# A change to a kernel

A Trainium2 kernel in Tile. Each change is traced through the code before it is run; then its result is given, and at the end why.

## The inputs

From the reference program:

~~~python
D_MODEL = 2048
BATCH = 1
SEQ = 512
DEPTH = 1
HEAD_DIM = 128
D_MIX = D_MODEL
FOX_HEADS = 8
NSA_HEADS = 8
NSA_KV_HEADS = 2
NSA_GROUP = NSA_HEADS // NSA_KV_HEADS
CMP_LEN = 32
CMP_STRIDE = 16
CMP_HIDDEN = 2 * HEAD_DIM
SLC_LEN = 64
SLC_TOPK = 16
WINDOW = 512
Q_BLOCK = 128
D_FF = ((8 * D_MODEL // 3 + 255) // 256) * 256
ROPE_THETA = 10000.0
NORM_EPS = 1e-6
MASK_VALUE = -1e30
SEL_BONUS = 1e6
D_IN = (3 * FOX_HEADS * HEAD_DIM + FOX_HEADS + NSA_HEADS * HEAD_DIM
        + 6 * NSA_KV_HEADS * HEAD_DIM + 3 * NSA_HEADS)
kernel_name = "hymba_fox_nsa_adaln_block"
_drawn_inputs = setup_inputs
def setup_inputs(seed: int = 0) -> dict:
    key = jax.random.key(seed)
    ks = jax.random.split(key, 24)
    f32 = jnp.float32
    nrm = lambda k, shape, s: jax.random.normal(k, shape, f32) * s
    L = DEPTH
    x = jax.random.normal(ks[0], (BATCH, SEQ, D_MODEL), f32)
    c = jax.random.normal(ks[1], (BATCH, D_MODEL), f32)
    offset = jax.random.randint(ks[2], (BATCH, 1), 0, 1024, dtype=jnp.int32)
    positions = offset + jnp.arange(SEQ, dtype=jnp.int32)[None, :]
    return {
        "x": x,
        "c": c,
        "positions": positions,
        "w_ada": nrm(ks[3], (L, D_MODEL, 6 * D_MODEL), 0.5 * D_MODEL ** -0.5),
        "b_ada": nrm(ks[4], (L, 6 * D_MODEL), 0.02),
        "norm_attn": 1.0 + nrm(ks[5], (L, D_MODEL), 0.02),
        "norm_ffn": 1.0 + nrm(ks[6], (L, D_MODEL), 0.02),
        "w_in": nrm(ks[7], (L, D_MODEL, D_IN), D_MODEL ** -0.5),
        "b_fgate": 2.0 + nrm(ks[8], (L, FOX_HEADS), 0.5),
        "cmp_pos": nrm(ks[9], (L, CMP_LEN, HEAD_DIM), 0.02),
        "w_kc1": nrm(ks[10], (L, CMP_LEN * HEAD_DIM, CMP_HIDDEN), (CMP_LEN * HEAD_DIM) ** -0.5),
        "w_kc2": nrm(ks[11], (L, CMP_HIDDEN, HEAD_DIM), CMP_HIDDEN ** -0.5),
        "w_vc1": nrm(ks[12], (L, CMP_LEN * HEAD_DIM, CMP_HIDDEN), (CMP_LEN * HEAD_DIM) ** -0.5),
        "w_vc2": nrm(ks[13], (L, CMP_HIDDEN, HEAD_DIM), CMP_HIDDEN ** -0.5),
        "beta_fox": 1.0 + nrm(ks[14], (L, FOX_HEADS * HEAD_DIM), 0.02),
        "beta_nsa": 1.0 + nrm(ks[15], (L, NSA_HEADS * HEAD_DIM), 0.02),
        "w_out": nrm(ks[16], (L, D_MIX, D_MODEL), D_MIX ** -0.5),
        "w_gate": nrm(ks[17], (L, D_MODEL, D_FF), D_MODEL ** -0.5),
        "w_up": nrm(ks[18], (L, D_MODEL, D_FF), D_MODEL ** -0.5),
        "w_down": nrm(ks[19], (L, D_FF, D_MODEL), D_FF ** -0.5),
        "final_norm": 1.0 + nrm(ks[20], (D_MODEL,), 0.02),
    }
def setup_inputs(seed=0):
    import zlib
    import numpy as np
    out = dict(_drawn_inputs(seed))
    spreads = {}
    factors = {'norm_attn': 8.0,
     'norm_ffn': 8.0,
     'cmp_pos': 8.0,
     'beta_fox': 8.0,
     'beta_nsa': 8.0,
     'final_norm': 2.878}
    for name, (base, spread) in spreads.items():
        noise = np.random.default_rng([zlib.crc32(name.encode()), seed]).standard_normal(out[name].shape)
        drawn = base * np.exp(spread * noise) if base else spread * noise
        out[name] = __import__('jax').numpy.asarray(drawn.astype(out[name].dtype))
    for name, factor in factors.items():
        out[name] = (out[name] * factor).astype(out[name].dtype)
    return out
~~~

## The kernel

This version passes the check below. Parts that the changes do not touch are left out, as marked.

~~~python
from contextlib import ExitStack
import numpy as np
import concourse.bass as bass
import concourse.tile as tile
from concourse import mybir
from concourse._compat import with_exitstack
F32 = mybir.dt.float32
F32R = mybir.dt.float32r
I32 = mybir.dt.int32
AF = mybir.ActivationFunctionType
OP = mybir.AluOpType
AX = mybir.AxisListType
P = 128
T = 512
NT = T // P
D = 2048
ND = D // P
DFF = 5632
HD = 128
FH = 8
NH = 8
EPS = 1e-6
# ... lines 23 to 29 stand in the diff
NCMP = 31
C_QF, C_KF, C_VF, C_FL = 0, 1024, 2048, 3072
C_QN, C_KC, C_VC = 3080, 4104, 4360
C_KS, C_VS, C_KW, C_VW, C_GN = 4616, 4872, 5128, 5384, 5640
D_IN = 5664
MAGIC = 12582912.0
TWO_PI = 6.283185307179586
PI_C = 3.1415925
GC = 0.7978845608028654
K_ID, K_FRQ, K_NEG, K_ONE = 0, 128, 129, 257
K_TRI, K_CM, K_CN = 258, 770, 898
K_ALL = 1026
def _constants():
    c = np.zeros((P, K_ALL), np.float32)
    i = np.arange(P)
    c[:, K_ID:K_ID + P] = np.eye(P, dtype=np.float32)
    c[:, K_ONE] = 1.0
# ... lines 47 to 52 left out
    q = np.arange(NT)[None, :, None] * P + i[:, None, None]
# ... lines 54 to 58 left out
def _pi_parts():
    out, rest = [], TWO_PI
    for _ in range(3):
        e = 2.0 ** (np.floor(np.log2(rest)) - 7)
        v = np.floor(rest / e) * e
        out.append(float(v))
        rest -= v
    out.append(float(np.float32(rest)))
    return out
@with_exitstack
def hymba_block(ctx: ExitStack, tc: tile.TileContext, x, c, positions, w_ada, b_ada, norm_attn,
# ... lines 70 to 73 left out
    w_ada, w_in, w_out = w_ada[0], w_in[0], w_out[0]
    w_gate, w_up, w_down = w_gate[0], w_up[0], w_down[0]
    w_kc1, w_kc2, w_vc1, w_vc2 = w_kc1[0], w_kc2[0], w_vc1[0], w_vc2[0]
    def pool(stack, name, bufs=1, **kw):
        return stack.enter_context(tc.tile_pool(name=name, bufs=bufs, **kw))
    con = pool(ctx, "con")
    aw = ExitStack()
    act = pool(aw, "act")
    wts = pool(aw, "wts")
# ... lines 83 to 86 left out
    def uid(s):
        n_uid[0] += 1
        return f"{s}_{n_uid[0]}"
    SETS = {"mm": 4, "s": 3, "o": 1}
    BANKS_A = ["mm"] * 4
    BANKS_B = ["s", "s", "s", "o"]
    ctx.enter_context(tc.manual_schedule(engines={mybir.EngineType.SP}))
    def bank(tag, shape=(P, T)):
        return ps.tile(list(shape), F32, tag=tag, name=uid("ps" + tag), bufs=SETS[tag])
    def split_ap(t):
        return t.bitcast(F32)
    cs = con.tile([P, K_TRI], F32, name="cs")
    nc.sync.dma_start(cs, cst[:, 0:K_TRI])
    ident = cs[:, K_ID:K_ID + P]
    one_col = cs[:, K_ONE:K_ONE + 1]
    md = ExitStack()
    mid = pool(md, "mid")
    st = ExitStack()
    early = pool(st, "early")
    st.enter_context(tc.manual_schedule())
    crow = early.tile([ND, P], F32, name="crow")
# ... lines 108 to 117 stand in the diff
    nc.gpsimd.dma_start(rows1[112:128], norm_ffn.rearrange("o (r p) -> (o r) p", p=P))
    rows2 = early.tile([64, P], F32, name="rows2")
    nc.gpsimd.dma_start(rows2[0:8], beta_fox.rearrange("o (r p) -> (o r) p", p=P))
    nc.gpsimd.dma_start(rows2[8:16], beta_nsa.rearrange("o (r p) -> (o r) p", p=P))
    nc.gpsimd.dma_start(rows2[16:32], final_norm.rearrange("(r p) -> r p", p=P))
    nc.gpsimd.dma_start(rows2[32:64], cmp_pos[0])
    posi = early.tile([P, T], I32, name="posi")
    nc.gpsimd.dma_start(posi, positions.to_broadcast([P, T]))
    bfg = con.tile([P, FH], F32, name="bfg")
    nc.gpsimd.dma_start(bfg, b_fgate.to_broadcast([P, FH]))
    sl = con.tile([P, ND], F32, name="sl")
    se = con.tile([P, ND], F32, name="se")
    b = bank("o")
    nc.tensor.transpose(b[:, 0:ND], crow, ident[0:ND, 0:ND])
    crow = b[:, 0:ND]
    nc.scalar.activation(se, crow, AF.Exp, scale=-1.0)
    nc.vector.tensor_scalar(se, se, 1.0, None, op0=OP.add)
    nc.vector.reciprocal(se, se)
    nc.vector.tensor_tensor(sl, crow, se, op=OP.mult)
    def rstd_of(ssum, n, name):
        v = con.tile([P, NT], F32, name=name)
        r = con.tile([P, NT], F32, name=name + "r")
        s = con.tile([P, NT], F32, name=name + "s")
        nc.vector.tensor_scalar(v, ssum, 1.0 / n, EPS, op0=OP.mult, op1=OP.add)
        nc.scalar.activation(s, v, AF.Sqrt)
        nc.vector.tensor_scalar(v, v, -0.5, None, op0=OP.mult)
        nc.vector.reciprocal(r, s)
        nc.vector.tensor_tensor(s, r, r, op=OP.mult)
        nc.vector.tensor_tensor(s, s, v, op=OP.mult)
        nc.vector.scalar_tensor_tensor(r, s, 1.5, r, op0=OP.add, op1=OP.mult)
        return r
    def rows_of(r, tag, s):
        b = bank(tag)
        for t in range(NT):
            nc.tensor.matmul(b[:, t * P:(t + 1) * P], r[:, t:t + 1].to_broadcast([P, P]), ident,
# ... lines 153 to 178 stand in the diff
    nc.vector.tensor_copy(vec[:, 0:P], b[:, 0:P])
    b = bank("s")
    nc.tensor.transpose(b[:, 0:64], rows2, ident[0:64, 0:64])
    nc.vector.tensor_copy(vec[:, P:], b[:, 0:64])
    b_mod = vec[:, 0:96]
    n_attn, n_ffn = vec[:, 96:112], vec[:, 112:128]
# ... lines 185 to 191 stand in the diff
        return fetch_w(parts, ct, nk, extra, src, width, bufs)()
    def fetch_w(parts, ct, nk=2, extra=None, src=None, width=T, bufs=3):
        pl = src or wts
        wr = pl.tile([P, nk, width], F32, tag="wr", name=uid("wr"), bufs=bufs)
        w = 0
        for part, n in parts:
            nc.sync.dma_start(wr[:, :, w:w + n], part(ct * nk * P, nk))
            w += n
        held = []
        def high():
            n_split[0] += 1
            if spare and n_split[0] % 3 == 0:
                both = spare[0].tile([P, 2, nk, width], F32R, tag="wx", name=uid("wx"), bufs=1)
                wh, wl = both[:, 0], both[:, 1]
            else:
                wh = pl.tile([P, nk, width], F32R, tag="wh", name=uid("wh"), bufs=2)
                wl = pl.tile([P, nk, width], F32R, tag="wl", name=uid("wl"), bufs=2)
            todo = [(slice(0, w), wr[:, :, 0:w])]
            if extra is not None:
                e = extra[:, ct * nk:(ct + 1) * nk, :]
                todo.append((slice(w, w + e.shape[2]), e))
            held.extend((wh, wl, todo))
            for sc, v in todo:
                nc.scalar.copy(wh[:, :, sc], v)
# ... lines 216 to 220 left out
        def halves():
# ... lines 222 to 227 left out
        def high_now():
            early_high.append(1)
            high()
        halves.high = high_now
        return halves
    def cols(wd, c0, n):
        def f(r0, nk):
            return wd[r0:r0 + nk * P, c0:c0 + n].rearrange("(k p) n -> p k n", p=P)
        return (f, n)
    def cols2(wd, c0, step, cnt, n):
        return [cols(wd, c0 + i * step, n) for i in range(cnt)]
    def mm_ws(dst, wh, wl, k, w0, ah, al, first, last):
        w = slice(w0, w0 + P)
        nc.tensor.matmul(dst, wh[:, k, w], ah, start=first, stop=False)
        nc.tensor.matmul(dst, wh[:, k, w], al, start=False, stop=False)
        nc.tensor.matmul(dst, wl[:, k, w], ah, start=False, stop=last)
    def mm_as(dst, wh, wl, ah, al, first, last, **kw):
        nc.tensor.matmul(dst, ah, wh, start=first, stop=False, **kw)
        nc.tensor.matmul(dst, al, wh, start=False, stop=False, **kw)
        nc.tensor.matmul(dst, ah, wl, start=False, stop=last, **kw)
    def gemm(parts, a, nchunk, outs, extra=None, order=None, n_ada=0, n_cmp=0, n_att=0, k0=0, k1=None,
             hook=None, start=0, first=()):
        order = list(range(nchunk)) if order is None else order
        for ct in range(k0 // 2, (nchunk if k1 is None else k1) // 2):
            i = ct - k0 // 2
            wh, wl = first[i]() if i < len(first) else load_w(parts, order[2 * ct] // 2, extra=extra)
# ... lines 254 to 262 left out
            if hook is not None:
# ... lines 264 to 267 left out
    def bank_pieces(out):
        kind, w0, n, b = out
        def ws(wh, wl, k, ahl, first, last):
            mm_ws(b, wh, wl, k, w0, *ahl, first, last)
        def tok(t):
            ts = slice(t * P, (t + 1) * P)
            def f(wh, wl, k, ahl, first, last):
                ah, al = ahl[0][:, ts], ahl[1][:, ts]
                if kind == "as":
                    mm_as(b[t][:, 0:n], wh[:, k, w0:w0 + n], wl[:, k, w0:w0 + n], ah, al, first, last)
                else:
                    pick = [v[:, k, 0:3 * P].rearrange("p (a b) -> p a b", b=P)[:, 0::2, :]
                            if kind == "as02" else v[:, k, w0:w0 + n] for v in (wh, wl)]
                    mm_as(b[t // 2][:, t % 2, :], pick[0], pick[1], ah, al,
                          first and t % 2 == 0, last, skip_group_check=True)
            return f
        return [ws] if kind == "ws" else [tok(t) for t in range(NT)]
    class Attention:
        def __init__(self):
            self.queue, self.wait, self.pv, self.credit = [], [], None, 0.0
        def step(self):
            if self.pv is not None:
                self.pv()
                self.pv = None
            if len(self.wait) >= LAG or (self.wait and not self.queue):
                it = self.wait.pop(0)
                it[1]()
                self.pv = it[2]
            if self.queue:
                it = self.queue.pop(0)
                it[0]()
                self.wait.append(it)
        def busy(self):
            return bool(self.queue or self.wait or self.pv)
        def run(self, n):
            self.credit += n
            while self.credit >= 1:
                self.credit -= 1
                if self.busy():
                    self.step()
        def drain(self):
            while self.busy():
                self.step()
    att = Attention()
    side_ada, side_cmp = [], []
    def pump(side, n):
        while n and side:
# ... lines 315 to 317 left out
            except StopIteration:
                side.pop(0)
    def ada_block(pl, sec, j, width=512, nj=2):
        acc = pl.tile([P, width], F32, tag="acc", name=uid("acc"), bufs=1)
        c0 = sec * D + j * width
        src = w_ada[:, c0:c0 + width].rearrange("(q p) n -> p q n", p=P)
        n = width // P
        for q0 in range(0, ND, nj):
            wr = wts.tile([P, nj, width], F32, tag="wr", name=uid("ad"), bufs=3)
            nc.sync.dma_start(wr, src[:, q0:q0 + nj, :])
            for q in range(nj):
                s = sl[:, q0 + q:q0 + q + 1]
                if q0 + q == 0:
                    nc.vector.tensor_scalar(acc, wr[:, q, :], s, None, op0=OP.mult)
                else:
                    nc.vector.scalar_tensor_tensor(acc, wr[:, q, :], s, acc, op0=OP.mult, op1=OP.add)
            yield
        b = bank("s")
        for i in range(n):
            nc.tensor.matmul(b[:, i:i + 1], acc[:, i * P:(i + 1) * P], one_col, start=True, stop=True,
                             skip_group_check=True)
        m0 = sec * ND + j * n
        nc.vector.tensor_tensor(mod[:, m0:m0 + n], b[:, 0:n], b_mod[:, m0:m0 + n], op=OP.add)
    a_vec = con.tile([P, 2, ND], F32, name="a_vec")
    def scale_vec(which, i0, n):
        s0 = (1 if which == 0 else 4) * ND + i0
        nv = n_attn if which == 0 else n_ffn
        nc.vector.scalar_tensor_tensor(a_vec[:, which, i0:i0 + n], mod[:, s0:s0 + n], 1.0,
                                       nv[:, i0:i0 + n], op0=OP.add, op1=OP.mult)
    def act_tile(name, i):
        h = act.tile([P, T], F32R, tag="ah", name=uid(name + "h"), bufs=ND)
# ... lines 349 to 362 stand in the diff
        nc.vector.tensor_tensor(l, t, split_ap(h), op=OP.subtract)
        u.append((h, l))
    cosT = sinT = None
    def tables():
        nonlocal cosT, sinT
        cosT = mid.tile([P, T], F32, tag="cos", name="cosT")
        sinT = mid.tile([P, T], F32, tag="sin", name="sinT")
        ang = posi.bitcast(F32)
        nc.scalar.copy(ang, posi)
        nc.vector.tensor_scalar(ang, ang, cs[:, K_FRQ:K_FRQ + 1], None, op0=OP.mult)
        yield
        for dst, turn in ((sinT, 0.0), (cosT, 0.25)):
            kk = mid.tile([P, T], F32, tag="wx", name=uid("kk"))
            nc.vector.tensor_scalar(kk, ang, 1.0 / TWO_PI, turn, op0=OP.mult, op1=OP.add)
            yield
            nc.vector.tensor_scalar(kk, kk, MAGIC, None, op0=OP.add)
            yield
            nc.vector.tensor_scalar(kk, kk, MAGIC, None, op0=OP.subtract)
            yield
            cur = ang
            for pc in _pi_parts():
                nc.vector.scalar_tensor_tensor(dst, kk, -pc, cur, op0=OP.mult, op1=OP.add)
                cur = dst
                yield
            if turn:
                nc.vector.tensor_scalar(dst, dst, TWO_PI / 4, None, op0=OP.add)
                yield
            nc.vector.tensor_scalar(dst, dst, PI_C, -PI_C, op0=OP.min, op1=OP.max)
            yield
        for dst in (sinT, cosT):
            nc.scalar.activation(dst, dst, AF.Sin)
    S0 = [bank(t) for t in BANKS_B]
    S1 = [bank("mm") for _ in range(3)]
# ... lines 396 to 399 left out
    NJ = ND // 2
    HJ = NJ // 2
    def w_pairs(j):
        s1 = fetch_w(p_s1, j, src=early, width=3 * P, bufs=2)
        if j < HJ:
            return [fetch_w(p_qn, j), s1]
        i = 2 * (j - HJ)
# ... lines 407 to 409 left out
    def units(w, pr, outs, n):
        return [unit(w, k, 2 * pr + k, n, m, outs) for k in range(2) for m in range(len(outs))]
    def keep_half():
        nonlocal part
        part = mid.tile([P, 4, T], F32, tag="wx", name="part")
        for m in range(4):
            if m % 2:
                nc.vector.tensor_copy(part[:, m, :], S0[m])
            else:
                nc.scalar.copy(part[:, m, :], S0[m])
        S0[:] = [bank(t) for t in BANKS_B]
    xsp = dram.tile([ND, P, T], F32, name="xsp")
    SLOTS = 8 * NJ
    def due(step, what):
        for n in range(7, SLOTS, 8):
            if step == n + (LAGS0 if n == 7 else LAGS)[what]:
# ... lines 426 to 446 stand in the diff
        if i < 3 and 1 <= j - (r < 7) < NJ and i < len(fetched[j - (r < 7)]):
            fetched[j - (r < 7)][i].high()
        if j == 1 and r < 2:
            fetched[0][r].high()
        i = AT.get(r, 3) if j < NJ else AT_END.get(r, 3)
        if 1 < j <= NJ and i < len(fetched[j - 1]):
            w = fetched[j - 1][i]()
            halves.setdefault(j - 1, []).append(w)
            pr = 2 * (j - 1 - HJ) + i // 2
# ... lines 456 to 497 stand in the diff
            for k2, sec in ((0, 1), (1, 0)):
                m0 = sec * ND + 2 * jj
                nc.vector.tensor_tensor(mod[:, m0:m0 + 2], sums[jj][:, 2 * k2:2 * k2 + 2], b_mod[:, m0:m0 + 2],
                                        op=OP.add)
            scale_vec(0, jj * 2, 2)
            pend = [modulate(i) for i in (2 * jj, 2 * jj + 1)]
            if jj == 0:
                halves[0] = [fetched[0][0]()]
        n = due(step, 2)
        if n is not None:
            for p in pend:
                modulate_low(*p)
            jj = n // 8
            if jj == 0:
                halves[0].append(fetched[0][1]())
            if jj < HJ:
                todo += units(halves[jj][0], jj, S0, ND // 2) + units(halves[jj][1], jj, S1, ND)
            if jj == HJ - 1:
                todo.append(keep_half)
        n = due(step, 3 if step < SLOTS else 2)
        if n is not None and n // 8 >= HJ:
            todo += units(halves[n // 8][1], n // 8, S1, ND)
# ... lines 520 to 534 stand in the diff
    pb = pool(at, "pb")
    ca = pa.tile([P, K_ALL - K_CM], F32, name="ca")
    cmask, cneg = ca[:, 0:P], ca[:, P:]
    def sc_tile(name):
        return pa.tile([P, T], F32, tag="sc", name=uid(name), bufs=5)
    def pair(tag, bufs, name, shape=(P, T)):
        return (pa.tile(list(shape), F32R, tag=tag + "h", name=uid(name + "h"), bufs=bufs),
                pa.tile(list(shape), F32R, tag=tag + "l", name=uid(name + "l"), bufs=bufs))
    def roped(src, dst, scale, ct, snt, n):
        sw = sc_tile("sw")[:, 0:n]
        r = sc_tile("r")[:, 0:n]
        nc.scalar.activation(sw[0:64], src[64:128], AF.Copy, scale=scale)
        nc.scalar.activation(sw[64:128], src[0:64], AF.Copy, scale=scale)
        nc.vector.scalar_tensor_tensor(r, src, scale, ct, op0=OP.mult, op1=OP.mult)
        nc.gpsimd.tensor_tensor(sw, sw, snt, op=OP.mult)
        nc.gpsimd.tensor_tensor(r, r, sw, op=OP.add)
        h, l = dst
        nc.scalar.copy(h, r)
        nc.vector.tensor_tensor(l, r, split_ap(h), op=OP.subtract)
    def evac_pair(src, dst, scale=None):
        h, l = dst
        if scale is None:
            nc.scalar.copy(h, src)
            nc.vector.tensor_tensor(l, src, split_ap(h), op=OP.subtract)
        else:
            nc.scalar.activation(h, src, AF.Copy, scale=scale)
            nc.vector.scalar_tensor_tensor(l, src, scale, split_ap(h), op0=OP.mult, op1=OP.subtract)
# ... lines 562 to 566 left out
    def v_tiles():
        return (pb.tile([P, NT, 256], F32R, tag="vh", name=uid("vh"), bufs=2),
                pb.tile([P, NT, 256], F32R, tag="vl", name=uid("vl"), bufs=2))
    def v_banks():
        return [bank("mm", (P, 2, 256)) for _ in range(2)]
# ... lines 572 to 582 left out
    def compress(which, w1, w2d):
        hb = bank("s", (P, 256))
        for s in range(2):
            if s == 0:
                both = mid.tile([P, 2, 16, 64], F32R, tag="wx", name=uid("cA"))
                A = both[:, 0], both[:, 1]
            else:
                A = [pb.tile([P, 3 * NT + 1, P], F32R, tag="pt" + c, name=uid("cA"), bufs=1)
                     .rearrange("p a b -> p (a b)")[:, 0:1024].rearrange("p (l b) -> p l b", b=64) for c in "hl"]
            for g in range(2):
                raw = q_tmp("cr").rearrange("p (l b) -> p l b", b=32)
                nc.vector.tensor_tensor(
                    raw, S0[2 * which + g].rearrange("p (b l) -> p l b", l=16),
                    posT[:, 16 * s:16 * s + 16].unsqueeze(2).to_broadcast([P, 16, 32]), op=OP.add)
# ... lines 597 to 616 left out
        nc.scalar.copy(g1, hb[0:63])
        nc.vector.tensor_tensor(g2, g1, g1, op=OP.mult)
        nc.vector.tensor_scalar(g2, g2, 0.044715 * GC, GC, op0=OP.mult, op1=OP.add)
        nc.vector.tensor_tensor(g2, g2, g1, op=OP.mult)
        nc.scalar.activation(g2, g2, AF.Tanh)
        nc.vector.tensor_scalar(g2, g2, 1.0, 0.5, op0=OP.add, op1=OP.mult)
        nc.vector.tensor_tensor(g2, g1, g2, op=OP.mult)
        yield
        b = bank("s", (P, 2, 64))
        for m in range(2):
            nc.tensor.transpose(b[:, m, 0:63], g2[:, m * P:(m + 1) * P], ident[0:63, 0:63])
            nc.vector.tensor_copy(ht[:, m, :, 0:NCMP], b[:, m].rearrange("p (g b) -> p g b", b=32)[:, :, 0:NCMP])
        yield
        if which == 0:
            b = bank("s", (P, 2, 32))
# ... lines 632 to 636 left out
            nc.scalar.copy(sw[0:64], b[64:128])
            nc.scalar.copy(sw[64:128], b[0:64])
            for g in range(2):
                nc.vector.tensor_tensor(kr[:, g, 0:NCMP], b[:, g, 0:NCMP], cosT[:, 31::16], op=OP.mult)
                nc.vector.tensor_tensor(sw[:, g, 0:NCMP], sw[:, g, 0:NCMP], sinT[:, 31::16], op=OP.mult)
                nc.vector.tensor_tensor(kr[:, g, 0:NCMP], kr[:, g, 0:NCMP], sw[:, g, 0:NCMP], op=OP.add)
            nc.scalar.copy(kch, kr)
            nc.vector.tensor_tensor(kcl, kr, split_ap(kch), op=OP.subtract)
        else:
            for g in range(2):
                b = bank("s", (P, P))
                for m in range(2):
                    hr = pa.tile([P, 4, 32], F32, tag="hr", name=uid("hr"), bufs=1)
                    nc.vector.tensor_copy(hr, ht[:, m, g:g + 1, :].to_broadcast([P, 4, 32]))
# ... lines 651 to 654 left out
    def z_qn(g, nxt, **kw):
        Z = [bank("mm") for _ in range(4)]
        gemm([cols(w_in, C_QN + 512 * g, 512)], u, ND, [("ws", i * P, P, Z[i]) for i in range(4)], **kw)
        w = nxt()
        if g == 0:
            for i in range(4):
                nc.vector.tensor_tensor(part[:, i, :], part[:, i, :], Z[i], op=OP.add)
# ... lines 662 to 669 left out
    w_v0 = z_qn(0, lambda: ahead(p_v0, extra=wsm), k0=ND // 2, start=ND // 2, first=z_first)
    nc.sync.dma_start(ca, cst[:, K_CM:])
    side_cmp.append(compress(0, w_kc1, w_kc2))
    side_cmp.append(compress(1, w_vc1, w_vc2))
    bks = [bank("mm", (P, 288)) for _ in range(NT)]
    gemm(p_v0, u, ND, [("as", 0, 288, bks)], extra=wsm, n_cmp=7, first=w_v0)
# ... lines 676 to 679 left out
    zsm = pa.tile([P, NT, 32], F32, name="zsm")
    vn = {0: v_tiles()}
    for t in range(NT):
        nc.scalar.copy(zsm[:, t, :], bks[t][:, 256:288])
        evac_pair(bks[t][:, 0:256], (vn[0][0][:, t, :], vn[0][1][:, t, :]))
    lf = pa.tile([P, NT, 8], F32, name="lf")
    la = pa.tile([P, NT, 8], F32, name="la")
    lb = pa.tile([P, NT, 8], F32, name="lb")
    nc.vector.tensor_tensor(lf, zsm[:, :, 0:8], bfg[:, None, :].to_broadcast([P, NT, 8]), op=OP.add)
    nc.scalar.activation(la, lf, AF.Abs)
    nc.scalar.activation(la, la, AF.Exp, scale=-1.0)
    nc.scalar.activation(la, la, AF.Ln, bias=1.0)
    nc.vector.tensor_scalar(lb, lf, 0.0, None, op0=OP.min)
    nc.vector.tensor_tensor(lf, lb, la, op=OP.subtract)
    gate = pa.tile([P, NT, 24], F32, name="gate")
    nc.scalar.activation(gate, zsm[:, :, 8:32], AF.Exp, scale=-1.0)
    nc.vector.tensor_scalar(gate, gate, 1.0, None, op0=OP.add)
    nc.vector.reciprocal(gate, gate)
    b = bank("s")
    for t in range(NT):
        nc.tensor.matmul(b[0:8, t * P:], lf[:, t, :], tri[:, 0:T - t * P],
                         start=t == 0, stop=t == NT - 1)
    cumd = dram.tile([8, 4, T], F32, name="cumd")
    cum = [pa.tile([8, T], F32R, tag="sc", name=f"cum{i}", bufs=5) for i in range(4)]
    nc.scalar.copy(cum[0], b[0:8, :])
# ... lines 705 to 710 left out
    spare.append(mid)
    todo_ada = [(sec, j) for sec in (2, 3, 4) for j in range(4)]
    side_ada.extend(ada_block(pa, sec, j) for sec, j in todo_ada[:9])
    osp = dram.tile([FH + NH, P, T], F32, name="osp")
    osum = {}
    def branch_items(qp, kp, vp, v0, gcol, bias, pv_done, obank, first, pre=None):
        box = {}
        def score(t):
            def f():
                n = (t + 1) * P
                qs = slice(t * P, n)
                s = bank("s")[:, 0:n]
                nc.tensor.matmul(s, qp[0][:, qs], kp[0][:, 0:n], start=True, stop=False)
                nc.tensor.matmul(s, qp[0][:, qs], kp[1][:, 0:n], start=False, stop=False)
                nc.tensor.matmul(s, qp[1][:, qs], kp[0][:, 0:n], start=False, stop=bias is None)
                if bias is not None:
                    L, R, r0 = bias
                    nc.tensor.matmul(s, L[r0:r0 + 4, qs], R[r0:r0 + 4, 0:n], start=False, stop=True)
                nc.vector.tensor_tensor(s[:, qs], s[:, qs], cs[:, K_NEG:K_NEG + P], op=OP.add)
                mx = pa.tile([P, 1], F32, tag="mx", name=uid("mx"), bufs=4)
                ls = pa.tile([P, 1], F32, tag="ls", name=uid("ls"), bufs=4)
                nc.vector.tensor_reduce(mx, s, axis=AX.X, op=OP.max, negate=True)
                p = sc_tile("p")[:, 0:n]
                nc.scalar.activation(p, s, AF.Exp, bias=mx, accum_out=ls)
                nc.vector.reciprocal(ls, ls)
                if gcol is not None:
# ... lines 737 to 740 left out
        def flip(t):
            def f():
                if t == 0:
                    for c in "hl":
                        box[c] = pb.tile([P, 3 * NT + 1, P], F32R, tag="pt" + c, name=uid("pt"), bufs=1)
                tb = bank("s", (P, NT, P))
                for k in range(t + 1):
                    nc.tensor.transpose(tb[:, k, :], box["p", t][:, k * P:(k + 1) * P], ident)
                evac_pair(tb[:, 0:t + 1, :], [box[c][:, t:4 * t + 1:3, :] for c in "hl"])
            return f
        def pv():
            if first:
                obank["o"] = bank("o")
                if pre is not None:
                    pre(obank["o"])
            n = 3 * NT
            for i, (vi, pi, k) in enumerate([(vi, 0, k) for k in range(NT) for vi in range(2)]
                                            + [(0, 1, k) for k in range(NT)]):
                nc.tensor.matmul(obank["o"][:, k * P:], vp[vi][:, k, v0:v0 + P],
                                 box["hl"[pi]][:, 4 * k:3 * k + NT, :], start=first and pre is None and i == 0,
                                 stop=pv_done is not None and i == n - 1)
            if pv_done is not None:
                pv_done(obank["o"])
        return [(score(t), flip(t), pv if t == NT - 1 else None) for t in range(NT)]
    def head_out(grp, h):
        def f(ob):
            o = sc_tile("o")
            nc.scalar.copy(o, ob)
            nc.scalar.dma_start(osp[8 * grp + h], o)
            if h == 0:
                osum[grp] = [pa.tile([P, T], F32, tag="osum", name=f"osum{grp}")]
                nc.scalar.activation(osum[grp][0], ob, AF.Square)
                return
            sq = sc_tile("sq")
            nc.scalar.activation(sq, ob, AF.Square)
            if grp == 0 and h == FH - 1:
                osum[grp].append(sq)
            else:
                nc.gpsimd.tensor_tensor(osum[grp][0], osum[grp][0], sq, op=OP.add)
        return f
    def sum_rstd(tiles, n, tag, name, b=None):
        b = bank(tag) if b is None else b
        for i, a in enumerate(tiles):
            for t in range(NT):
                nc.tensor.matmul(b[:, t:t + 1], a[:, t * P:(t + 1) * P], one_col, start=i == 0 and t == 0,
                                 stop=i == len(tiles) - 1, skip_group_check=True)
        return rstd_of(b[:, 0:NT], n, name)
    def nsa_items(g):
        box = {}
        def score(t):
            def f():
                qs = slice(t * P, (t + 1) * P)
                sb = bank("s", (P, 4, 32))
# ... lines 794 to 799 left out
                mneg = cneg[:, 32 * t:32 * t + 32][:, None, :].to_broadcast([P, 4, 32])
                mone = cmask[:, 32 * t:32 * t + 32][:, None, :].to_broadcast([P, 4, 32])
                nc.vector.tensor_tensor(p, sb, mneg, op=OP.add)
                m4 = pa.tile([P, 4], F32, tag="m4", name=uid("m4"), bufs=2)
                nc.vector.tensor_reduce(m4, p, axis=AX.X, op=OP.max)
                nc.vector.tensor_tensor(p, p, m4.unsqueeze(2).to_broadcast([P, 4, 32]), op=OP.subtract)
                nc.scalar.activation(p, p, AF.Exp)
                nc.vector.tensor_tensor(p, p, mone, op=OP.mult)
                nc.vector.tensor_reduce(m4, p, axis=AX.X, op=OP.add)
                nc.vector.tensor_scalar(m4, m4, 1e-30, None, op0=OP.max)
                nc.vector.reciprocal(m4, m4)
                nc.vector.tensor_tensor(m4, m4, gate[:, t, 12 * g:12 * g + 12:3], op=OP.mult)
                nc.vector.tensor_tensor(p, p, m4.unsqueeze(2).to_broadcast([P, 4, 32]), op=OP.mult)
                box["p", t] = p
            return f
        def flip(t):
            def f():
# ... lines 817 to 819 left out
                tb = bank("s", (P, P))
                nc.tensor.transpose(tb, box["p", t].rearrange("p h b -> p (h b)"), ident)
                evac_pair(tb, (box["c"][0][:, qs], box["c"][1][:, qs]))
            return f
        items = [(score(t), flip(t), None) for t in range(NT)]
# ... lines 825 to 840 left out
    bkk = bank("mm")
    gemm(p_v1, u, ND, [("ws", P, P, bkk), ("as02", 0, 2 * P, bks)], n_ada=1, n_att=R_C, first=w_v1)
# ... lines 843 to 847 left out
    w_qk = z_qn(1, lambda: ahead(p_qk[0]), n_ada=1, n_att=R_D, first=w_q1)
# ... lines 849 to 852 left out
    def mix_chunk(src, i, rb):
        (nc.gpsimd if i >= FH or i % 2 else nc.vector).tensor_tensor(src, src, rb, op=OP.mult)
        h, l = act_tile("y", i)
        nc.scalar.activation(h, src, AF.Copy, scale=beta[:, i:i + 1])
        nc.vector.scalar_tensor_tensor(l, src, beta[:, i:i + 1], split_ap(h), op0=OP.mult, op1=OP.subtract)
# ... lines 858 to 862 left out
    def mix_nsa():
        while "r" not in rs_n:
            yield
        rb = rows_of(rs_n["r"], "s", q_tmp("rbn"))
# ... lines 867 to 874 left out
    for pr in range(4):
        Z = [bank("mm") for _ in range(4)]
        gemm(p_qk[pr], u, ND, [("ws", i * P, P, Z[i]) for i in range(4)], n_ada=1, n_att=R_F, first=w_qk)
# ... lines 878 to 880 left out
        for i in range(2):
# ... lines 882 to 885 left out
            qk.append((q, k))
        bks = v_banks()
        gemm(p_vf, u, ND, [("as2", 0, 256, bks)], n_ada=1, n_att=R_V,
             hook=mix_hook if pr == 3 else None, first=w_vf)
# ... lines 890 to 892 left out
        if pr % 2 == 0:
            L = mid.tile([P, T], F32R, tag="cos", name=uid("L"))
            R = mid.tile([P, T], F32R, tag="sin", name=uid("R"))
# ... lines 896 to 901 left out
        if pr == 0:
            att.queue.append((lambda: None,
                              lambda: rs_n.update(r=sum_rstd(osum[1], NH * HD, "s", "rsn")), None))
# ... lines 905 to 908 left out
    while "r" not in rs_n:
        att.step()
    pump(side_mix, 1000)
    def out_group(i0, n, tags):
        Z = [bank(t) for t in tags[:n]]
        return [cols(w_out, i0 * P, n * P)], y, ND, [("ws", m * P, P, Z[m]) for m in range(n)]
    order = list(range(8, 16)) + list(range(8))
# ... lines 916 to 918 left out
    rb = rows_of(sum_rstd(osum[0], FH * HD, "o", "rsf"), "o", q_tmp("rbf"))
# ... lines 920 to 937 left out
    def add_sq(src, i, acc, name):
        if i == 0:
            acc["t"] = sqp.tile([P, T], F32, tag="osum", name=name)
            nc.scalar.activation(acc["t"], src, AF.Square)
            return
        sq = sqp.tile([P, T], F32, tag="sq", name=uid("sq"), bufs=3)
        nc.scalar.activation(sq, src, AF.Square)
        if i < acc["n"]:
            nc.gpsimd.tensor_tensor(acc["t"], acc["t"], sq, op=OP.add)
        else:
            sum_tok(acc, sq, False, i == ND - 1)
    def sum_tok(acc, a, first, last):
        for t in range(NT):
            nc.tensor.matmul(acc["b"][:, t:t + 1], a[:, t * P:(t + 1) * P], one_col, start=first and t == 0,
                             stop=last, skip_group_check=True)
    def res_add(i0, Z, sec, acc, name):
        for m in range(len(Z)):
            i = i0 + m
            nc.vector.scalar_tensor_tensor(hT[i], Z[m], mod[:, sec * ND + i:sec * ND + i + 1], hT[i],
                                           op0=OP.mult, op1=OP.add)
            if acc is not None:
                add_sq(hT[i], i, acc, name)
# ... lines 960 to 964 left out
    raw, sums, hx, lx, hs, ls = {}, {}, {}, {}, {}, {}
    def w_load(s):
        g, k = divmod(s, KG)
# ... lines 968 to 971 left out
    def w_sums(s):
        f, t = raw[s], ring1.tile([P, 4, HT], F32, tag="sum", name=uid("sum"), bufs=2)
        nc.vector.tensor_tensor(t[:, 0:2, :], f[:, 1:3, :], f[:, 0:1, :].to_broadcast([P, 2, HT]), op=OP.add)
        nc.vector.tensor_tensor(t[:, 2, :], t[:, 0, :], f[:, 2, :], op=OP.add)
        nc.vector.tensor_tensor(t[:, 3, :], t[:, 2, :], f[:, 3, :], op=OP.add)
        sums[s] = t
    def x_high(s):
        hx[s] = ring1.tile([P, 3, HT], F32R, tag="hx", name=uid("hx"), bufs=3)
        nc.scalar.copy(hx[s], raw[s][:, 1:4, :])
    def x_low(s):
        lx[s] = ring1.tile([P, 3, HT], F32R, tag="lx", name=uid("lx"), bufs=4)
        nc.scalar.activation(lx[s], raw[s][:, 1:4, :], AF.Copy, scale=-1.0)
        nc.gpsimd.dma_start(split_ap(lx[s]), raw[s][:, 1:4, :], accum_op=OP.add)
    def s_high(s):
        hs[s] = ring1.tile([P, 4, HT], F32R, tag="hs", name=uid("hs"), bufs=2)
        nc.scalar.copy(hs[s], sums[s])
    def s_split(s):
# ... lines 989 to 991 left out
        nc.vector.tensor_tensor(ls[s], sums[s], split_ap(hs[s]), op=OP.subtract)
    V, tmix, ur = {}, {}, {}
    def u_raw(k):
        ur[k] = []
        for i in (k, k + KG):
            dst = hT[i] if k < 5 else ev.tile([P, T], F32, tag="ev", name=uid("ur"), bufs=6)
            nc.vector.scalar_tensor_tensor(dst, hT[i], a_vec[:, 1, i:i + 1], rb, op0=OP.mult, op1=OP.mult)
            ur[k].append(dst.rearrange("p (a b) -> p a b", b=HT))
# ... lines 1000 to 1007 left out
    def u_split(k):
        a, b = ur.pop(k)
        t = tmix.pop(k)
        h, l = (upool[k // 5].tile([P, 7, HT], F32R, tag="u" + c, name=uid("u" + c), bufs=5 if k < 5 else 3)
                for c in "hl")
        sa, sb = (mod[:, 3 * ND + i:3 * ND + i + 1] for i in (k, k + KG))
        for lo, n, v, sh in ((0, 1, a[:, 0:1, :], sa), (1, 2, b, sb), (3, 2, t[:, 0:2, :], None),
                            (5, 1, t[:, 2:3, :], dsh[:, k:k + 1]), (6, 1, t[:, 3:4, :], sb)):
            d = slice(lo, lo + n)
            if sh is None:
                nc.scalar.copy(h[:, d, :], v)
                nc.vector.tensor_tensor(l[:, d, :], v, split_ap(h)[:, d, :], op=OP.subtract)
            else:
                nc.scalar.activation(h[:, d, :], v, AF.Identity, bias=sh)
                nc.vector.scalar_tensor_tensor(l[:, d, :], v, sh, split_ap(h)[:, d, :], op0=OP.add, op1=OP.subtract)
# ... lines 1023 to 1026 left out
    def pe(s):
        g, k = divmod(s, KG)
# ... lines 1029 to 1032 left out
        for name, kind, wi, vi in PROD:
# ... lines 1034 to 1036 left out
            for j in range(2):
                o, js = B[name][:, j, :], slice(j * P, (j + 1) * P)
                nc.tensor.matmul(o, wh[:, wi, js], vh[:, vi, :], start=k == 0 and j == 0, stop=False,
                                 skip_group_check=True)
                nc.tensor.matmul(o, wh[:, wi, js], vl[:, vi, :], start=False, stop=False, skip_group_check=True)
                nc.tensor.matmul(o, wl[:, wi, js], vh[:, vi, :], start=False, stop=k == KG - 1,
                                 skip_group_check=True)
    def ev_tile():
        return ev.tile([P, 2, HT], F32, tag="ev", name=uid("ev"), bufs=6)
    def evac(g):
        g2, g1, u1, u2 = (ev_tile() for _ in range(4))
        tt = nc.vector.tensor_tensor
        nc.scalar.copy(g2, B["P1"])
        tt(g1, g2, B["P2"], op=OP.add)
        tt(g2, g2, B["P6"], op=OP.subtract)
        tt(u1, g2, B["P7"], op=OP.add)
        tt(g2, g2, B["P5"], op=OP.subtract)
        tt(u2, B["P5"], u1, op=OP.subtract)
        tt(g2, g2, B["P3"], op=OP.add)
        tt(u1, u1, B["P4"], op=OP.add)
# ... lines 1057 to 1065 left out
    side_ada.extend(ada_block(pf, sec, j) for sec, j in todo_ada[9:])
    for i0, n, g in ((0, 4, g0), (4, 2, g1), (6, 4, BANKS_A), (10, 4, BANKS_B), (14, 2, BANKS_A)):
# ... lines 1068 to 1070 left out
        def x_hook(ct):
            if ct == k0 // 2 + 2:
                for i in range(i0, i0 + n):
                    nc.sync.dma_start(hT[i], xsp[i])
            if i0 == 10 and 2 <= ct < 8:
                w_load(ct - 2)
            if i0 == 14:
                if ct == 2:
                    hsum["b"] = bank("s")
# ... lines 1080 to 1096 left out
    dsh = con.tile([P, KG], F32, name="dsh")
    nc.vector.tensor_tensor(dsh, mod[:, 3 * ND + KG:4 * ND], mod[:, 3 * ND:3 * ND + KG], op=OP.subtract)
    r2 = rstd_of(hsum["b"][:, 0:NT], D, "rs2")
# ... lines 1100 to 1104 left out
    kk = ExitStack()
    ps2 = pool(kk, "ps2", space=bass.MemoryType.PSUM, reuse_waits="tile")
# ... lines 1107 to 1111 left out
    def ada_load(n):
        j, q = divmod(n, 4)
        ada5[n] = ring2.tile([P, 4, HT], F32, tag="tmix", name=uid("ad"), bufs=2)
# ... lines 1115 to 1120 left out
            acc5[j] = ring2.tile([P, HT], F32, tag="acc", name=uid("acc"), bufs=2)
# ... lines 1122 to 1124 left out
    def ada_sum(j):
        b = ps2.tile([P, T], F32, tag="y", name=uid("py"), bufs=8)
        acc = acc5.pop(j)
        for i in range(2):
            nc.tensor.matmul(b[:, i:i + 1], acc[:, i * P:(i + 1) * P], one_col, start=True, stop=True,
                             skip_group_check=True)
# ... lines 1131 to 1144 left out
    for s in range(S):
# ... lines 1146 to 1148 left out
        if s + 3 < KG:
            u_raw(s + 3)
            if s + 3 == KG - 1:
                rs.close()
                upool.append(pool(us1, "u1", side="right", reuse_waits="tile"))
# ... lines 1154 to 1188 left out
    wts = region("wts2")
# ... lines 1190 to 1266 left out
def kernel(**inputs):
# ... lines 1268 to 1271 left out
    for name in _INS + ["cst"]:
        a = _constants() if name == "cst" else np.ascontiguousarray(inputs[name])
        arrays[f"in_{name}_dram"] = a
        args.append(nc.dram_tensor(f"in_{name}_dram", a.shape, mybir.dt.from_np(a.dtype),
                                   kind="ExternalInput").ap())
    args.append(nc.dram_tensor("out_0_dram", (1, T, D), F32, kind="ExternalOutput").ap())
# ... lines 1278 to 1281 left out
~~~

## The check

Each version is built for the chip and then run in the instruction-level simulator with its race detector on. The run must end, and the outputs must be finite and agree with the reference within bounds. A version can fail by a data race, a semaphore race, a deadlock, NaN or inf, wrong values, a read of memory that it has not written, or a refusal by the build. The simulator fills memory that was never written with NaN and refuses most reads of bytes that still belong to an earlier tile. Tile gives a tile its slot at its first write; tiles of one tag take their slots in the order in which the code first writes them, while other ready work may be reordered; a deadlock over slots is found when the kernel is built.

## Change 1, to the kernel above

~~~diff
--- before.py
+++ after.py
@@ -23,7 +23,8 @@
 ADW = 8
 LAG = 2
 LAGS = 2, 3, 5, 7
-LAGS0 = 1, 2, 3, 0
+LAGS0 = 1, 1, 2, 0
+TAB = 44
 KEEP = 9
 R_C, R_D, R_F, R_V = 1.0, 1.0, 1.0, 0.6
 SCALE = HD ** -0.5
@@ -108,10 +109,9 @@
     nc.sync.dma_start(crow, c[0].rearrange("(q p) -> q p", p=P))
     xtok = {}
     for t in range(NT):
-        for g in range(2):
-            xt = early.tile([P, 2, T], F32, tag="adw", name=uid("xtok"), bufs=ADW)
-            nc.sync.dma_start(xt, x[t * P:(t + 1) * P, g * 1024:(g + 1) * 1024].rearrange("p (a b) -> p a b", b=T))
-            xtok[t, g] = xt
+        for g in range(4):
+            xtok[t, g] = act.tile([P, T], F32, tag="al", name=uid("xtok"), bufs=ND)
+            nc.sync.dma_start(xtok[t, g], x[t * P:(t + 1) * P, g * T:(g + 1) * T])
     rows1 = early.tile([P, P], F32, name="rows1")
     nc.gpsimd.dma_start(rows1[0:96], b_ada.rearrange("o (r p) -> (o r) p", p=P))
     nc.gpsimd.dma_start(rows1[96:112], norm_attn.rearrange("o (r p) -> (o r) p", p=P))
@@ -153,26 +153,47 @@
                              start=True, stop=True)
         nc.scalar.copy(s, b)
         return s
-    ssq = con.tile([P, NT], F32, name="ssq")
     ssq4 = early.tile([P, NT, 4], F32, name="ssq4")
     xT = early.tile([P, ND, T], F32, name="xT")
+    std = early.tile([P, NT], F32, name="std")
     tags = BANKS_A + BANKS_B
-    for t in range(NT):
+    def squares(t):
         for g in range(4):
-            src = xtok[t, g // 2][:, g % 2, :]
+            junk = early.tile([P, T], F32, tag="mt", name=uid("junk"), bufs=2)
+            if g % 2 == 0:
+                nc.scalar.activation(junk, xtok[t, g], AF.Square, accum_out=ssq4[:, t, g:g + 1])
+            else:
+                nc.vector.scalar_tensor_tensor(junk, xtok[t, g], 1.0, xtok[t, g], op0=OP.mult, op1=OP.mult,
+                                               accum_out=ssq4[:, t, g:g + 1])
+    def token_scale(t):
+        v, r, s = (early.tile([P, 1], F32, name=uid("rs1")) for _ in range(3))
+        nc.vector.tensor_reduce(v, ssq4[:, t, :], axis=AX.X, op=OP.add)
+        nc.vector.tensor_scalar(v, v, 1.0 / D, EPS, op0=OP.mult, op1=OP.add)
+        nc.scalar.activation(s, v, AF.Sqrt)
+        nc.vector.tensor_scalar(v, v, -0.5, None, op0=OP.mult)
+        nc.vector.reciprocal(r, s)
+        nc.vector.tensor_tensor(s, r, r, op=OP.mult)
+        nc.vector.tensor_tensor(s, s, v, op=OP.mult)
+        nc.vector.scalar_tensor_tensor(r, s, 1.5, r, op0=OP.add, op1=OP.mult)
+        diag = early.tile([P, P], F32, tag="diag", name=uid("diag"), bufs=2)
+        nc.vector.tensor_scalar(diag, ident, r, None, op0=OP.mult)
+        nc.vector.scalar_tensor_tensor(std[:, t:t + 1], v, -2.0, r, op0=OP.mult, op1=OP.mult)
+        return diag
+    def turn(t, diag):
+        for g in range(4):
             b = bank(tags[(t * 4 + g) % 8], (P, 4, P))
             for i in range(4):
-                nc.tensor.transpose(b[:, i, :], src[:, i * P:(i + 1) * P], ident)
+                nc.tensor.matmul(b[:, i, :], xtok[t, g][:, i * P:(i + 1) * P], diag, start=True, stop=True)
             dst = xT[:, 4 * g:4 * g + 4, t * P:(t + 1) * P]
-            junk = early.tile([P, T], F32, tag="mt", name=uid("junk"), bufs=2)
-            if g % 2 == 0:
-                nc.scalar.activation(junk, src, AF.Square, accum_out=ssq4[:, t, g:g + 1])
+            if g == 3:
                 nc.vector.tensor_copy(dst, b)
             else:
-                nc.vector.scalar_tensor_tensor(junk, src, 1.0, src, op0=OP.mult, op1=OP.mult,
-                                               accum_out=ssq4[:, t, g:g + 1])
                 nc.scalar.copy(dst, b)
-    nc.vector.tensor_reduce(ssq, ssq4, axis=AX.X, op=OP.add)
+    squares(0)
+    for t in range(NT - 1):
+        diag = token_scale(t)
+        squares(t + 1)
+        turn(t, diag)
     vec = con.tile([P, P + 64], F32, name="vec")
     b = bank("s")
     nc.tensor.transpose(b[:, 0:P], rows1, ident)
@@ -185,7 +206,6 @@
     beta = vec[:, 128:144]
     fin = vec[:, 144:160]
     posT = vec[:, 160:192]
-    rstd1 = rows_of(rstd_of(ssq, D, "rs1"), "mm", early.tile([P, T], F32, name="rstd1"))
     mod = con.tile([P, 96], F32, name="mod")
     spare, n_split = [], [0]
     def load_w(parts, ct, nk=2, extra=None, src=None, width=T, bufs=3):
@@ -349,14 +369,11 @@
         l = act.tile([P, T], F32R, tag="al", name=uid(name + "l"), bufs=ND)
         return h, l
     u = []
-    xn = [act.tile([P, T], F32, tag="al", name=f"xn{i}", bufs=ND) for i in range(ND)]
-    def norm_x(i):
-        nc.vector.tensor_tensor(xn[i], xT[:, i, :], rstd1, op=OP.mult)
     def modulate(i):
         h = act.tile([P, T], F32R, tag="ah", name=uid("uh"), bufs=ND)
         t = early.tile([P, T], F32, tag="mt", name=uid("mt"), bufs=2)
         for dst in (h, t):
-            nc.scalar.activation(dst, xn[i], AF.Identity, scale=a_vec[:, 0, i:i + 1], bias=mod[:, i:i + 1])
+            nc.scalar.activation(dst, xT[:, i, :], AF.Identity, scale=a_vec[:, 0, i:i + 1], bias=mod[:, i:i + 1])
         return h, t
     def modulate_low(h, t):
         l = act.tile([P, T], F32R, tag="al", name=uid("ul"), bufs=ND)
@@ -426,21 +443,52 @@
                 return n
     def on_pe(n):
         j, r = divmod(n, 8)
-        return r < 5 if j == 0 else j <= HJ and 2 <= r < 6
-    tiles, accs, rows, sums, halves, fetched, todo = {}, {}, {}, {}, {}, {}, []
+        return r < 6 if j == 0 else j < 3 and 2 <= r < 6
+    tiles, accs, sums, halves, fetched, todo = {}, {}, {}, {}, {}, []
     extra_work = tables()
     AT, AT_END = {0: 0, 1: 1, 3: 2}, {0: 0, 1: 1, 5: 2}
-    norms = {4: (0, 1), 5: (2,), 6: (3,), 8: (4, 5)}
-    norms.update({9 + i: (6 + i,) for i in range(10)})
+    def load_ada(n):
+        j, r = divmod(n, 8)
+        tiles[n] = early.tile([P, 2, T], F32, tag="adw", name=uid("ad"), bufs=ADW)
+        for i, sec in ((0, 1), (1, 0)):
+            c0 = sec * D + j * 256
+            nc.sync.dma_start(tiles[n][:, :, i * 256:(i + 1) * 256],
+                              w_ada[:, c0:c0 + 256].rearrange("(q p) n -> p q n", p=P)[:, 2 * r:2 * r + 2, :])
+    def accumulate(n):
+        jj, q0 = n // 8, 2 * (n % 8)
+        if q0 == 0:
+            accs[jj] = early.tile([P, T], F32, tag="acc", name=uid("acc"), bufs=2)
+        acc = accs[jj]
+        for q in range(1 if on_pe(n) else 2):
+            sc1 = sl[:, q0 + q:q0 + q + 1]
+            if q0 + q == 0:
+                nc.vector.tensor_scalar(acc, tiles[n][:, q, :], sc1, None, op0=OP.mult)
+            else:
+                nc.vector.scalar_tensor_tensor(acc, tiles[n][:, q, :], sc1, acc, op0=OP.mult, op1=OP.add)
+    def columns(jj, src, one, last):
+        first = jj not in sums
+        if first:
+            sums[jj] = bank("mm")
+        for i in range(4):
+            nc.tensor.matmul(sums[jj][:, i:i + 1], src[:, i * P:(i + 1) * P], one,
+                             start=first and i == 0, stop=last, skip_group_check=True)
+    stdr = []
+    def std_row():
+        stdr.append(rows_of(std, "mm", early.tile([P, T], F32, name="stdr")))
+    def plain_x(i):
+        nc.vector.tensor_tensor(xT[:, i, :], xT[:, i, :], stdr[0], op=OP.mult)
+        nc.sync.dma_start(xsp[i], xT[:, i, :])
+    for n in range(3):
+        load_ada(n)
+    diag = token_scale(NT - 1)
+    accumulate(0)
+    turn(NT - 1, diag)
+    plain = list(range(ND))
     step = 0
     while step < SLOTS + 8 or todo:
         j, r = divmod(step, 8)
-        if j < NJ:
-            tiles[step] = early.tile([P, 2, T], F32, tag="adw", name=uid("ad"), bufs=ADW)
-            for i, sec in ((0, 1), (1, 0)):
-                c0 = sec * D + j * 256
-                nc.sync.dma_start(tiles[step][:, :, i * 256:(i + 1) * 256],
-                                  w_ada[:, c0:c0 + 256].rearrange("(q p) n -> p q n", p=P)[:, 2 * r:2 * r + 2, :])
+        if j < NJ and step not in tiles:
+            load_ada(step)
         if r == (3 if j else 7) and j < NJ:
             fetched[j] = w_pairs(j)
         i = {7: 0, 0: 1, 1: 2}.get(r, 3)
@@ -456,42 +504,15 @@
             if j > HJ and i != 1:
                 todo += units(w, pr, S0, ND)
         n = step - 1
-        if 0 <= n < SLOTS:
-            jj, q0 = n // 8, 2 * (n % 8)
-            if q0 == 0:
-                accs[jj] = early.tile([P, T], F32, tag="acc", name=uid("acc"), bufs=2)
-            acc = accs[jj]
-            for q in range(1 if on_pe(n) else 2):
-                sc1 = sl[:, q0 + q:q0 + q + 1]
-                if q0 + q == 0:
-                    nc.vector.tensor_scalar(acc, tiles[n][:, q, :], sc1, None, op0=OP.mult)
-                else:
-                    nc.vector.scalar_tensor_tensor(acc, tiles[n][:, q, :], sc1, acc, op0=OP.mult, op1=OP.add)
-        if step in norms:
-            for i in norms[step]:
-                norm_x(i)
+        if 1 <= n < SLOTS:
+            accumulate(n)
         n = step - 2
         if 0 <= n < SLOTS and on_pe(n):
-            jj, q = n // 8, 2 * (n % 8) + 1
-            first = n == 0 or not on_pe(n - 1)
-            if first:
-                rows[jj] = bank("mm")
-            nc.tensor.matmul(rows[jj], sl[:, q:q + 1].to_broadcast([P, P]), tiles[n][:, 1, :],
-                             start=first, stop=not on_pe(n + 1))
-            if not on_pe(n + 1):
-                row = early.tile([1, T], F32, tag="row", name=uid("row"), bufs=2)
-                nc.scalar.copy(row, rows[jj][0:1, :])
-                rows[jj] = row
+            q = 2 * (n % 8) + 1
+            columns(n // 8, tiles[n][:, 1, :], sl[:, q:q + 1], False)
         n = due(step, 0)
         if n is not None:
-            jj = n // 8
-            sums[jj] = bank("mm")
-            srcs = ([(rows.pop(jj), one_col[0:1, :])] if jj in rows else []) + [(accs.pop(jj), one_col)]
-            for av, one in srcs:
-                for i in range(4):
-                    nc.tensor.matmul(sums[jj][:, i:i + 1], av[:, i * P:(i + 1) * P], one,
-                                     start=i == 0 and one is srcs[0][1], stop=one is one_col,
-                                     skip_group_check=True)
+            columns(n // 8, accs.pop(n // 8), one_col, True)
         n = due(step, 1)
         if n is not None:
             jj = n // 8
@@ -520,15 +541,23 @@
         for _ in range(3 if step >= 8 * HJ + LAGS[3] else 1 + (len(todo) > KEEP)):
             if todo:
                 todo.pop(0)()
-        if step >= 14:
+        if step >= TAB:
             next(extra_work, None)
+        if step == SLOTS - 8:
+            std_row()
+        if step >= SLOTS + 2:
+            for _ in range(2):
+                if plain:
+                    plain_x(plain.pop(0))
         step += 1
         if step == SLOTS + 6:
             z_first = [fetch_w(p_qn, HJ + i) for i in range(3)]
             w = z_first[0]()
             z_first[0] = lambda w=w: w
-    for i in range(ND):
-        nc.sync.dma_start(xsp[i], xT[:, i, :])
+    for i in plain:
+        plain_x(i)
+    for _ in extra_work:
+        pass
     st.close()
     at = ExitStack()
     pa = pool(at, "pa")
~~~

### Trace

1. The diff, in order.
- Constants: `LAGS0` becomes 1, 1, 2, 0 and `TAB = 44` is new.
- `xtok`: eight `[P,2,T]` tiles of `early` tag "adw" become sixteen `[P,T]` tiles of `act` tag "al", bufs 16.
- Norm head: `ssq` goes. `std`, `squares`, `token_scale` and `turn` arrive, with tag "diag" bufs 2 and junk on "mt" bufs 2. Each transpose becomes a matmul against `diag`.
- `rstd1` and `xn` go, and `modulate` reads `xT[:, i, :]`.
- Loop helpers: `on_pe` changes, and `columns` adds straight into `sums[jj]` on tag "mm". `rows` and `norms` go.
- `std_row` and `plain_x` rebuild x in `xT` and store it to `xsp`.
- `extra_work` (the `tables()` generator) starts at step 44 instead of 14 and is exhausted after the loop.

2. Is the scale right? `v` becomes var+eps and then -0.5 of it. `r` is the reciprocal of the root, refined by `(s + 1.5) * r`. `std = v * -2 * r` gives (var+eps)*rstd, the root. The `turn` matmul takes `xtok[t,g][:, i*P:...]` [tokens, features] as lhsT and `diag` [tokens, tokens] as rhs. Its output is features by tokens, scaled per token. Four start=True matmuls go to disjoint columns; each clears the bits and overwrites, and none accumulates later. The values hold.

3. Who writes `std` and `ssq4` before they are read? `squares(0)` precedes the loop. The trip for t writes scale t, then squares t+1, then turns t. `token_scale(3)` comes after squares(3), which ran in the trip t=2. `std` columns 0..3 are all written before step 56. `diag` holds two slots and each is read by `turn` before the third is needed. Closed.

4. Do the "al" slots come free? `turn(3)` is the last reader of `xtok`. The first `ul` comes from `modulate_low` at step 7+2 = 9, later in program order. Sixteen slots hold sixteen tiles, so `ul` i waits only on earlier reads. Space in `early`: `rstd1` 2048 B and `row` 2×2048 B go; `stdr` 2048 B, `diag` 2×512 B and small columns arrive. This shrinks.

5. Do the four "mm" banks suffice? `S1` keeps three from its first write at step 9 or later, which leaves one.
- `sums[0]`: first written at step 2, closed and read at step 8 (`LAGS0` 1 and 1). `accumulate(7)` runs earlier in that same step, and the last PE column n=5 ran at step 7.
- `sums[1]`: n=10..13 at steps 12..15, closed at 17, read at 18.
- `sums[2]`: steps 20..23, closed at 25, read at 26.
- `sums[3]` on: opened at 33, read at 34.
- `std_row` at step 56 takes one bank and copies it out; `sums[6]` opens at 57.
- `sums[7]`: 65, read at 66.
There is never a second tile beside the three. `turn(3)` takes s, s, s, o before the first writes of `S0`, and its copies precede those too.

6. Does `plain_x` overwrite `xT` before `modulate` reads it? The last modulate (i=14, 15) is at step 66. `plain_x(0)` also runs at step 66, after it in the body. Rows 14 and 15 come at step 73 or later or in the tail. The store follows the multiply of the same row. Ordered.

7. The moved `tables()` still writes `kk = mid.tile([P, T], F32, tag="wx", name=uid("kk"))`. `keep_half` writes `part = mid.tile([P, 4, T], F32, tag="wx", name="part")`. `mid = pool(md, "mid")` has bufs=1, so both names share one slot. Which is written first? Before the change, step 14 did `ang`. With 18 yields (1 + 8 + 9) the generator was finished by step 32, and `keep_half` is appended only at 31+5 = 36. Both `kk` tiles came first. Now the generator starts at 44, so the pop step of `keep_half` has to be counted.

8. The `todo` queue. Each jj below HJ=4 adds 8+6 = 14 units.
- Step 9: 14 entries. Two pops at 9, 10, 11 leave 8; single pops empty it by 19.
- Step 20: 14 again. 8 after step 22, and 3 after step 27.
- Step 28: 17. Two pops for four steps leave 9 after 31, then 5 after 35.
- Step 36: 5+14 = 19 entries, then `keep_half` as the 20th.
- Pops: two each at 36, 37, 38 (6). Since `8 * HJ + LAGS[3]` = 39, three each at 39 (9), 40 (12), 41 (15), 42 (18), 43 (21). Units added from step 40 (j=5) stand behind it.
So `keep_half` runs at step 43, before the first trip of `tables()`.

9. At step 44 `next(extra_work)` converts and multiplies `ang`. At step 45 it first writes `kk` on the Vector engine, and the tag's one slot then belongs to `part`. When is `part` released? Its reader is in `z_qn(0)`: `nc.vector.tensor_tensor(part[:, i, :], part[:, i, :], Z[i], op=OP.add)`. That line is issued after the loop, and after `for _ in extra_work: pass` and `st.close()`. It also needs `Z`, gemm results over chunks ND//2 onwards.

10. Could the order be changed to let `z_qn` go first? `st.enter_context(tc.manual_schedule())` keeps this section in program order, and tiles of one tag are first written in code order. `part` came before `kk`, so `kk` waits for the release of `part`. The last use of `part`, `roped(part[:, i, :], ...)` in `z_qn(0)`, reads `cosT` and `sinT`. `cosT` and `sinT` depend on `kk`. Would a second slot exist? No `bufs` is given in either call, and the pool default is 1. Would a one-step error in step 8's count rescue it? The second `kk`, at step 53, meets the same slot, and `tables()` would have to end before `keep_half`. That is 18 steps away. The cycle stands.

11. Weighing. Scale arithmetic, "al" reuse, "mm" occupancy and the in-place `plain_x` all close. The one fault is certain on every schedule: `kk` waits for `part`, whose last use waits behind `kk`. The forecast is a deadlock over the "wx" slot, found when the kernel is built.

Verdict before the run: it deadlocks (chance of passing: 4 in 100).

### Result

The version deadlocked.

~~~text
DeadlockException: Deadlock detected!
Tile kk_202_996 (needed by I-997, InstTensorScalarPtr from kernel.py::393) is waiting for a slot of tag 'wx' of pool 'mid' (bufs=1); all of that tag's slots are held by part_948.
Tile wr_223_1109 (needed by I-1110, InstDMACopy from kernel.py::218) is waiting for a slot of tag 'wr' of pool 'wts' (bufs=3); all of that tag's slots are held by wr_192_938, wr_193_940, wr_222_1107.
If the tiles on a line above must be live at the same time, raise bufs= for their tag or give some of them another tag.
  line 1307, in kernel: with tile.TileContext(nc) as tc:
~~~

## Trying a fix

Steps 7 to 10 found it: `kk_202_996` waits for the single "wx" slot of `mid` that `part_948` holds. `wr_223_1109` is likely stalled behind it. The delayed tables need a slot apart from `part`; `early` outlives `extra_work`, and `TAB` can stay.

~~~diff
--- before.py
+++ after.py
@@ -390,5 +390,5 @@
         yield
         for dst, turn in ((sinT, 0.0), (cosT, 0.25)):
-            kk = mid.tile([P, T], F32, tag="wx", name=uid("kk"))
+            kk = early.tile([P, T], F32, tag="kk", name=uid("kk"), bufs=1)
             nc.vector.tensor_scalar(kk, ang, 1.0 / TWO_PI, turn, op0=OP.mult, op1=OP.add)
             yield
~~~

The first `kk` no longer depends on `part`, and the second follows the first one's last read in program order, so one slot serves both. It costs 2048 bytes per partition in `early`, where the change removed 6144 and added about 3072 plus small columns, so it should fit. The remaining risk is a fault that the deadlock hid, in the late `plain_x` stores or the numbers. Chance of passing: 87 in 100.

The patched version passed the check.

The run confirms the cure in the simulator; the patched version was not run on a chip. The wait of `kk` on `part` is gone, no order is added, and `TAB = 44` stands, so the change keeps all its parts. The price is 2048 bytes per partition in `early`. The pass agrees that the "wr" wait was a consequence and that `early` has room.

## Why change 1 failed

The rule comes from the check's statement: tiles of one tag are first written in code order, so on a one-slot tag the earlier tile's last use must not stand behind the later tile's first write. Before the change, the start at step 14 protected these lines: `kk` was written at steps 15 and 23, and the generator ended at 32, before `keep_half`.

On a chip. The build stops while the instructions are being ordered, so no program exists and nothing reaches a chip.

The trace in hindsight. The forecast of a deadlock was right. Steps 7 to 9 decided it and hold: the generator's start moved from 14 to 44, `keep_half` was recounted to step 43, and the printed use of `part` was found in `z_qn(0)`. One aside in step 10 is overstated: `tables()` need not end before `keep_half`. Only the last read of the second `kk`, at step 59, has to come first, which is 16 steps after 43 and not 18. The conclusion is unchanged. Step 10 leaned on program order under `tc.manual_schedule()` for the section up to `st.close()`, and on `cosT` and `sinT` depending on `kk` for `z_qn`. The patched version keeps the scale arithmetic, the "al" reuse, the "mm" occupancy and `plain_x`, and it passed, so the run found no fault in them.

To carry over. When a change delays a generator or deferred work, list the tags it first-writes and count, step by step, whether other tiles of the same tag now come first and hold all its slots (here the only one), with a last use that cannot run until the delayed work has run, because it stands behind that work in an engine's stream or depends on it.
